# Ordering of the feed-forward block's first product copy against the last reads of the residual ring

A Trainium2 kernel in raw Bass, reviewed for correctness before it was run.

## The reference

~~~python
import math
import jax, jax.numpy as jnp
from jax import lax
import numpy as np
D_MODEL = 2048
BATCH = 1
SEQ = 512
DEPTH = 1
DEC_BATCH = 1
DEC_SEQ = 32
PAST_LEN = 1024
CHUNK = 64
Q_BLOCK = 128
D_MIX = D_MODEL
ATT_WIDTH = D_MIX // 2
ML_WIDTH = D_MIX - ATT_WIDTH
ATT_HEADS = 8
ATT_DV = ATT_WIDTH // ATT_HEADS
ATT_DQK = ATT_DV // 2
ML_HEADS = 8
ML_DK = ML_WIDTH // ML_HEADS
ML_DV = ML_WIDTH // ML_HEADS
CONV_W = 4
D_FF = 4 * D_MODEL
EPS = 1e-6
N_IN = 3 * ATT_WIDTH + 4 * ML_WIDTH + 2 * ML_HEADS
kernel_name = 'hymba_diffattn_mlstm_stream_step'
def rms_norm(x, w):
    xf = x.astype(jnp.float32)
    y = xf * lax.rsqrt(jnp.mean(xf * xf, axis=-1, keepdims=True) + EPS)
    return (y * w.astype(jnp.float32)).astype(x.dtype)
def split_in(h):
    sizes = (ATT_WIDTH,) * 3 + (ML_WIDTH,) * 4 + (ML_HEADS,) * 2
    cuts = [int(c) for c in np.cumsum(sizes)[:-1]]
    return jnp.split(h, cuts, axis=-1)
def causal_conv(u, buf, w, b):
    L = u.shape[1]
    full = jnp.concatenate([buf.astype(u.dtype), u], axis=1)
    acc = b
    for j in range(CONV_W):
        acc = acc + full[:, j:j + L] * w[j]
    return jax.nn.silu(acc), full[:, L:]
def diff_attn_block(q, k, v, lam, mask):
    s = jnp.einsum('bqhcd,bkhcd->bhcqk', q.astype(jnp.float32), k.astype(jnp.float32)) * (ATT_DQK ** -0.5)
    if mask is not None:
        s = jnp.where(mask, s, -jnp.inf)
    p = jax.nn.softmax(s, axis=-1)
    a = p[:, :, 0] - lam * p[:, :, 1]
    return jnp.einsum('bhqk,bkhd->bqhd', a, v.astype(jnp.float32)).astype(v.dtype)
def diff_attn_prompt(q, k, v, lam):
    B, L = q.shape[0], q.shape[1]
    nb = L // Q_BLOCK
    qb = jnp.moveaxis(q.reshape(B, nb, Q_BLOCK, ATT_HEADS, 2, ATT_DQK), 1, 0)
    key_chunk = jnp.arange(L) // CHUNK
    def body(args):
        i, qi = args
        q_chunk = (i * Q_BLOCK + jnp.arange(Q_BLOCK)) // CHUNK
        mask = key_chunk[None, :] <= q_chunk[:, None]
        return diff_attn_block(qi, k, v, lam, mask)
    out = lax.map(body, (jnp.arange(nb), qb))
    return jnp.moveaxis(out, 0, 1).reshape(B, L, ATT_HEADS, ATT_DV)
def mlstm_chunk(carry, inp):
    C, n, m = carry
    q, k, v, ig, lf = inp
    L = q.shape[2]
    b = jnp.cumsum(lf, axis=-1)
    causal = jnp.tril(jnp.ones((L, L), dtype=bool))
    log_d = jnp.where(causal, b[..., :, None] - b[..., None, :] + ig[..., None, :], -jnp.inf)
    log_inter = b + m[..., None]
    m_t = jnp.maximum(log_inter, jnp.max(log_d, axis=-1))
    d = jnp.exp(log_d - m_t[..., None])
    w_inter = jnp.exp(log_inter - m_t)
    qk = jnp.einsum('bhtd,bhsd->bhts', q, k) * d
    num = w_inter[..., None] * jnp.einsum('bhtd,bhde->bhte', q, C) + jnp.einsum('bhts,bhse->bhte', qk, v)
    den = w_inter * jnp.einsum('bhtd,bhd->bht', q, n) + jnp.sum(qk, axis=-1)
    h = num / jnp.maximum(jnp.abs(den), jnp.exp(-m_t))[..., None]
    m_new = m_t[..., -1]
    w_c = jnp.exp(b[..., -1] + m - m_new)
    w_s = jnp.exp(b[..., -1:] - b + ig - m_new[..., None])
    C_new = w_c[..., None, None] * C + jnp.einsum('bhs,bhsd,bhse->bhde', w_s, k, v)
    n_new = w_c[..., None] * n + jnp.einsum('bhs,bhsd->bhd', w_s, k)
    return (C_new, n_new, m_new), h
def mlstm_prompt(carry, q, k, v, ig, lf):
    B, H, L, _ = q.shape
    nc = L // CHUNK
    blk = lambda t: jnp.moveaxis(t.reshape(B, H, nc, CHUNK, *t.shape[3:]), 2, 0)
    carry, h = lax.scan(mlstm_chunk, carry, (blk(q), blk(k), blk(v), blk(ig), blk(lf)))
    return carry, jnp.moveaxis(h, 0, 2).reshape(B, H, L, ML_DV)
def heads(u):
    B, L, _ = u.shape
    return u.reshape(B, L, ML_HEADS, -1).transpose(0, 2, 1, 3).astype(jnp.float32)
def layer(x, l, p, past):
    B, L, _ = x.shape
    xn = rms_norm(x, p['norm1_w'])
    aq, ak, av, mq, mk, mv, mo, mi, mf = split_in(xn @ p['w_in'])
    q = rms_norm(aq.reshape(B, L, ATT_HEADS, 2, ATT_DQK), p['q_norm_w'])
    k = rms_norm(ak.reshape(B, L, ATT_HEADS, 2, ATT_DQK), p['k_norm_w'])
    v = av.reshape(B, L, ATT_HEADS, ATT_DV)
    lam_init = 0.8 - 0.6 * math.exp(-0.3 * l)
    lqk = p['lambda_qk'].astype(jnp.float32)
    lam = jnp.exp(jnp.sum(lqk[0] * lqk[1])) - jnp.exp(jnp.sum(lqk[2] * lqk[3])) + lam_init
    if past is None:
        att = diff_attn_prompt(q, k, v, lam)
        conv_buf = jnp.zeros((B, CONV_W - 1, 2 * ML_WIDTH), x.dtype)
        C0 = jnp.zeros((B, ML_HEADS, ML_DK, ML_DV), jnp.float32)
        n0 = jnp.zeros((B, ML_HEADS, ML_DK), jnp.float32)
        m0 = jnp.zeros((B, ML_HEADS), jnp.float32)
    else:
        k_cache, v_cache, C0, n0, m0, conv_buf = past
        k_all = jnp.concatenate([k_cache.reshape(B, -1, ATT_HEADS, 2, ATT_DQK).astype(k.dtype), k], axis=1)
        v_all = jnp.concatenate([v_cache.astype(v.dtype), v], axis=1)
        att = diff_attn_block(q, k_all, v_all, lam, None)
        C0 = C0.astype(jnp.float32)
        n0 = n0.astype(jnp.float32)
        m0 = m0.astype(jnp.float32)
    att = (rms_norm(att, p['att_norm_w']) * (1.0 - lam_init)).reshape(B, L, ATT_WIDTH).astype(x.dtype)
    qk_c, conv_new = causal_conv(jnp.concatenate([mq, mk], axis=-1), conv_buf, p['conv_w'], p['conv_b'])
    qh = heads(qk_c[..., :ML_WIDTH])
    kh = heads(qk_c[..., ML_WIDTH:]) * (ML_DK ** -0.5)
    vh = heads(mv)
    gates = (jnp.concatenate([mi, mf], axis=-1) + p['b_gates']).astype(jnp.float32)
    ig = gates[..., :ML_HEADS].transpose(0, 2, 1)
    lf = jax.nn.log_sigmoid(gates[..., ML_HEADS:]).transpose(0, 2, 1)
    if past is None:
        (C1, n1, m1), h = mlstm_prompt((C0, n0, m0), qh, kh, vh, ig, lf)
    else:
        (C1, n1, m1), h = mlstm_chunk((C0, n0, m0), (qh, kh, vh, ig, lf))
    h = h.transpose(0, 2, 1, 3)
    o = jax.nn.sigmoid(mo.astype(jnp.float32)).reshape(B, L, ML_HEADS, ML_DV)
    ml = (rms_norm(h, p['ml_norm_w']) * o).reshape(B, L, ML_WIDTH).astype(x.dtype)
    x = x + jnp.concatenate([att, ml], axis=-1) @ p['w_out']
    hn = rms_norm(x, p['norm2_w'])
    x = x + jnp.square(jax.nn.relu(hn @ p['w_up'])) @ p['w_down']
    return x, (k.reshape(B, L, ATT_HEADS, 2 * ATT_DQK), v, C1, n1, m1, conv_new)
def setup_inputs(seed: int = 0) -> dict:
    key = jax.random.key(seed)
    ks = jax.random.split(key, 24)
    nrm = lambda kk, shape, s: s * jax.random.normal(kk, shape, jnp.float32)
    b_gates = jnp.concatenate([nrm(ks[12], (DEPTH, ML_HEADS), 0.1),
                               3.0 + nrm(ks[13], (DEPTH, ML_HEADS), 0.1)], axis=-1)
    return {
        'x_prompt': nrm(ks[0], (BATCH, SEQ, D_MODEL), 1.0),
        'x_sample': nrm(ks[1], (DEC_BATCH, DEC_SEQ, D_MODEL), 1.0),
        'cache_k': nrm(ks[2], (DEPTH, DEC_BATCH, PAST_LEN, ATT_HEADS, 2 * ATT_DQK), 1.0),
        'cache_v': nrm(ks[3], (DEPTH, DEC_BATCH, PAST_LEN, ATT_HEADS, ATT_DV), 1.0),
        'state_C': nrm(ks[4], (DEPTH, DEC_BATCH, ML_HEADS, ML_DK, ML_DV), 0.1),
        'state_n': nrm(ks[5], (DEPTH, DEC_BATCH, ML_HEADS, ML_DK), 0.1),
        'state_m': nrm(ks[6], (DEPTH, DEC_BATCH, ML_HEADS), 0.5),
        'state_conv': nrm(ks[7], (DEPTH, DEC_BATCH, CONV_W - 1, 2 * ML_WIDTH), 1.0),
        'norm1_w': 1.0 + nrm(ks[8], (DEPTH, D_MODEL), 0.02),
        'w_in': nrm(ks[9], (DEPTH, D_MODEL, N_IN), D_MODEL ** -0.5),
        'conv_w': nrm(ks[10], (DEPTH, CONV_W, 2 * ML_WIDTH), CONV_W ** -0.5),
        'conv_b': nrm(ks[11], (DEPTH, 2 * ML_WIDTH), 0.02),
        'b_gates': b_gates,
        'q_norm_w': 1.0 + nrm(ks[14], (DEPTH, ATT_DQK), 0.02),
        'k_norm_w': 1.0 + nrm(ks[15], (DEPTH, ATT_DQK), 0.02),
        'lambda_qk': nrm(ks[16], (DEPTH, 4, ATT_DQK), 0.1),
        'att_norm_w': 1.0 + nrm(ks[17], (DEPTH, ATT_DV), 0.02),
        'ml_norm_w': 1.0 + nrm(ks[18], (DEPTH, ML_DV), 0.02),
        'w_out': nrm(ks[19], (DEPTH, D_MIX, D_MODEL), D_MIX ** -0.5),
        'norm2_w': 1.0 + nrm(ks[20], (DEPTH, D_MODEL), 0.02),
        'w_up': nrm(ks[21], (DEPTH, D_MODEL, D_FF), D_MODEL ** -0.5),
        'w_down': nrm(ks[22], (DEPTH, D_FF, D_MODEL), D_FF ** -0.5),
    }
def reference(x_prompt, x_sample, cache_k, cache_v, state_C, state_n, state_m, state_conv,
              norm1_w, w_in, conv_w, conv_b, b_gates, q_norm_w, k_norm_w, lambda_qk,
              att_norm_w, ml_norm_w, w_out, norm2_w, w_up, w_down):
    yp, ys = x_prompt, x_sample
    sp, ss = [], []
    for l in range(DEPTH):
        p = {'norm1_w': norm1_w[l], 'w_in': w_in[l], 'conv_w': conv_w[l], 'conv_b': conv_b[l],
             'b_gates': b_gates[l], 'q_norm_w': q_norm_w[l], 'k_norm_w': k_norm_w[l],
             'lambda_qk': lambda_qk[l], 'att_norm_w': att_norm_w[l], 'ml_norm_w': ml_norm_w[l],
             'w_out': w_out[l], 'norm2_w': norm2_w[l], 'w_up': w_up[l], 'w_down': w_down[l]}
        yp, st_p = layer(yp, l, p, None)
        ys, st_s = layer(ys, l, p, (cache_k[l], cache_v[l], state_C[l], state_n[l],
                                    state_m[l], state_conv[l]))
        sp.append(st_p)
        ss.append(st_s)
    k_prompt, v_prompt, C_prompt, n_prompt, m_prompt, conv_prompt = [jnp.stack([s[i] for s in sp]) for i in range(6)]
    k_sample, v_sample, C_sample, n_sample, m_sample, conv_sample = [jnp.stack([s[i] for s in ss]) for i in range(6)]
    return (yp, ys, k_prompt, v_prompt, C_prompt, n_prompt, m_prompt, conv_prompt,
            k_sample, v_sample, C_sample, n_sample, m_sample, conv_sample)
_drawn_inputs = setup_inputs
def setup_inputs(seed=0):
    import zlib
    import numpy as np
    out = dict(_drawn_inputs(seed))
    spreads = {}
    factors = {'q_norm_w': 5.559,
     'k_norm_w': 3.015,
     'att_norm_w': 5.625,
     'ml_norm_w': 8.0,
     'norm2_w': 3.427}
    for name, (base, spread) in spreads.items():
        noise = np.random.default_rng([zlib.crc32(name.encode()), seed]).standard_normal(out[name].shape)
        drawn = base * np.exp(spread * noise) if base else spread * noise
        out[name] = __import__('jax').numpy.asarray(drawn.astype(out[name].dtype))
    for name, factor in factors.items():
        out[name] = (out[name] * factor).astype(out[name].dtype)
    return out
~~~

## The kernel before

This version failed with a data race:

~~~text
RaceCondition: Single-core race (core 0)
WRITE(y_first) without proper synchronization with prior op READ(x2_ring) which is Activation instruction #902, but this WRITE is only synchronized with Activation instructions through #900.
Prior Instruction I-8565 : ACT Activation wait:S[x_acc]>=29 out=[dt.float32@tmp0_set:[[544, 128], [1, 544]]] in=[dt.float32@x2_ring_set:[[1632, 128], [1, 544]], 0, 1, 0] func=ActivationFunctionType.Square  update:S[x_sq]++1
Current Instruction I-8578 : ACT Activation wait:S[x2_stored0]>=64 out=[dt.float32@y_first_set:[[272, 128], [1, 272]]] in=[dt.float32@psum_set:[[4096, 128], [1, 272]], 0, 1, 0] func=ActivationFunctionType.Copy  update:S[y_copied]++1
~~~

Parts that the change does not touch are left out, as marked.

~~~python
from contextlib import ExitStack
import concourse.bass as bass
from concourse import mybir
D_MODEL, SEQ, DEC, PAST = 2048, 512, 32, 1024
HEADS, DK, DQK = 8, 128, 64
D_FF = 4 * D_MODEL
CONV_W = 4
EPS = 1e-6
LAM_INIT = 0.2
P = 128
T = SEQ + DEC
HB = T // 2
KT = D_MODEL // P
NCH = SEQ // P
PER_HEAD = 7
MK, MQ, K_, Q_, V_, MV, MO = range(7)
ROUNDS = HEADS * PER_HEAD
HALF = KT // 2
PAIRS = D_FF // P // 2
OUT_PAIRS = KT // 2
STEPS = 2 * PAIRS
EARLY = KT - 2
TWICE = 10
OUT_ORDER = ([(g, kk, kk == 0, kk == EARLY - 1) for g in range(TWICE) for kk in range(EARLY)]
             + [(g, kk, kk == 0, kk == KT - 1) for g in range(TWICE, KT) for kk in range(KT)]
             + [(KT + g, kk, kk == EARLY, kk == KT - 1) for g in range(TWICE) for kk in range(EARLY, KT)])
OUT_MAIN = (len(OUT_ORDER) - TWICE * (KT - EARLY)) // 4
OUT_SHIFT = 4
OUT_ENDS = [[g for i, (g, _, _, end) in enumerate(OUT_ORDER) if end and i // 4 == r] for r in range(4 * KT)]
U_GATES = 0
U_HEAD = 1
U_OUT = U_HEAD + ROUNDS
U_END = U_OUT + KT
QW = 4 * P
QUARTERS = 4 * U_END
PAD = CONV_W - 1
UW = T + 2 * PAD
CW = UW - PAD
CS = SEQ + PAD
SPLIT = [t for h in range(HEADS) for t in (h, HEADS + h)]
OUT_TILE = [8, 9, 10, 11, 12, 0, 1, 2, 3, 4, 5, 6, 13, 14, 7, 15]
# ... lines 42 to 44 left out
OFF = [0, 128, 384, 768]
AW = 1280
SAMPLE_KQ = 256 + P
ATO = {0: 0, 1: 512, 3: 896, 2: 1024}
SB = (PAST + DEC) // 3
BIG = 1e30
LN_MAX = 2.0 ** 63
GR = 40
S_N1 = 0
S_N2 = S_N1 + KT
S_CW = S_N2 + KT
S_CB = S_CW + 2 * HEADS * CONV_W
S_QN = S_CB + 2 * HEADS
S_KN = S_QN + 1
S_AN = S_KN + 1
S_MN = S_AN + 1
S_BG = S_MN + 1
S_M0 = S_BG + 1
S_SC = S_M0 + 1
S_LQ = S_SC + 2 * HEADS * PAD
S_ALL = S_LQ + 4 * DQK
ACT_LINKS = 7
N_CONSTS = 23
BETWEEN = (2, 5, 9, 13)
DVE_LINKS = 21
A11, A12, A21, A22 = range(4)
S_1, S_2, S_3 = range(3)
SLOT = (0, 1, 2, 0, 1, 3, 2)
PLACE = (0, 1, 3, 4, 5, 2, 6)
FREE_AFTER = (-3, -2, 0, 1, 2, -1, 3)
LO_AT = (2, 3, 4, 5, 6, 0, 1)
BW = HALF * P
FIRST_LOAD = 35
FIRST_SUM = {39: 0, 40: 1, 45: 2}
FIRST_HI = {39: 0, 41: 1, 42: 5, 43: 2}
FIRST_LO = {41: 0, 42: 1, 43: 5, 44: 2}
F_BYTES = 2 * 7 * HALF * HB * 4
# ... lines 82 to 94 left out
def build(nc, xT, wstream, wpairs, smalls, kcT, vc, c0, yT, k_out, v_out, st_out, m_out, conv_out):
    f32, f32r, bf16 = mybir.dt.float32, mybir.dt.float32r, mybir.dt.bfloat16
    ALU, ACT, AX = mybir.AluOpType, mybir.ActivationFunctionType, mybir.AxisListType
    ctx = ExitStack()
    with ctx:
        def sb(name, shape, dt=f32):
            return ctx.enter_context(nc.sbuf_tensor(name, shape, dt))
        def sem(name):
            return ctx.enter_context(nc.semaphore(name))
# ... lines 104 to 109 left out
        with nc.sbuf_tensor("res", [P, KT, T], f32) as res:
            pass
        hid = sb("hid", [P, 2, 8, HB])
        with nc.sbuf_tensor("form_raw", [P, 7, HALF, HB], f32) as form_raw:
            pass
        with (nc.sbuf_tensor("forms_lo", [P, 7, HALF, HB], f32r) as forms_lo,
              nc.sbuf_tensor("forms_hi", [P, 7, HALF, HB], f32r) as forms_hi):
            pass
        with nc.sbuf_tensor("under_t2", [P, 11, HALF, HB], f32):
            with nc.sbuf_tensor("t2_raw", [P, HALF, HB], f32) as t2_raw:
                pass
        with nc.sbuf_tensor("under_forms", [P, F_BYTES // 4], f32):
            with (nc.sbuf_tensor("wa", [P, 4, BW], f32) as wa, nc.sbuf_tensor("ws", [P, 3, BW], f32) as ws,
                  nc.sbuf_tensor("wp_hi", [P, 4, BW], f32r) as wp_hi, nc.sbuf_tensor("wp_lo", [P, 4, BW], f32r) as wp_lo,
                  nc.sbuf_tensor("x2_ring", [P, 3, T], f32) as x2_ring):
                pass
            with (nc.sbuf_tensor("under_ring", [P, 15 * BW], f32), nc.sbuf_tensor("y_first", [P, HB], f32) as y_first, nc.sbuf_tensor("x_first", [P, HB], f32) as x_first,
                  nc.sbuf_tensor("cbuf", [P, 2, 2, HB], f32) as cbuf):
# ... lines 128 to 134 left out
        with nc.sbuf_tensor("sq_lo", [P, 2, T], f32r) as sq_lo:
# ... lines 136 to 138 left out
        psum = ctx.enter_context(nc.psum_tensor("psum", [P, 8, 512], f32))
# ... lines 140 to 151 left out
        hid_dram = nc.dram_tensor("hidden_forms", [PAIRS, P, 7, HB], f32, kind="Internal").ap()
        rows_dram = nc.dram_tensor("gate_rows", [3, HEADS, T], f32, kind="Internal").ap()
# ... lines 154 to 158 left out
        x_loaded = [sem(f"x_loaded{i}") for i in range(8)]
        x_hi, x_sq, x_lo, x_acc = sem("x_hi"), sem("x_sq"), sem("x_lo"), sem("x_acc")
        norm_done, rstd_ready, acc_clear = sem("norm_done"), sem("rstd_ready"), sem("acc_clear")
        stored = sem("stored")
# ... lines 163 to 167 left out
        with phase_a:
            def sa(name, shape, dt=f32):
                return phase_a.enter_context(nc.sbuf_tensor(name, shape, dt))
# ... lines 171 to 179 left out
            with nc.sbuf_tensor("big_r", [P, 3, AW], f32r) as big_r:
# ... lines 181 to 335 left out
            def _(pool):
# ... lines 337 to 415 left out
                for j in range(KT):
                    if j == 0:
                        pool.wait_ge(acc_clear, 1)
                    if j < X2_FIRST:
                        t = X2_ORDER[j]
                        pool.wait_ge(out_taken, U_OUT + TWICE + j + 1)
                        pool.dma_start(yT[:, t, :], res[:, t, :]).then_inc(x_tile_moved[t], 16)
                    pool.wait_ge(x_sq, KT + j + 1)
                    nc.gpsimd.tensor_tensor(acc[:], acc[:], tmp[j % 3][:], ALU.add).then_inc(x_acc, 1)
                    pool.wait_ge(x_acc, KT + j + 1)
# ... lines 426 to 692 left out
            def _(act):
# ... lines 694 to 713 left out
                def x_square(k):
                    if k >= 4:
                        act.wait_ge(x_acc, k - 3)
                    nc.scalar.activation(squares[k % 4][:], res[:, k, :], ACT.Square).then_inc(x_sq, 1)
                act.dma_start(sm[:], smalls).then_inc(smalls_loaded, 16)
                for i in range(2):
# ... lines 720 to 800 left out
                        nc.scalar.activation(v_aug[:, 0:NCH, 0:DK], pp[:, 2, :].rearrange("p (c d) -> p c d", c=NCH), ACT.Copy)
                        nc.scalar.activation(v_tok[0:DEC, NCH, :], pp[0:DEC, 3, 0:P], ACT.Copy)
                        nc.scalar.activation(v_aug[0:DEC, NCH, 0:DK], pp[0:DEC, 3, 2 * P:3 * P], ACT.Copy)
                        nc.scalar.activation(kw_tok[0:DEC, NCH, :], pp[0:DEC, 3, P:2 * P], ACT.Copy,
                                             scale=ws_col[0:DEC, NCH, bass.ds(p.v, 1)]).then_inc(tok_act, 1)
                    def decay_exps():
                        act.wait_ge(decay_sum, (p + 1).v)
                        for c in range(NCH):
                            nc.scalar.activation(decay[:, c * P:(c + 1) * P], decay[:, c * P:(c + 1) * P], ACT.Exp,
                                                 scale=-1.0, bias=g_col[:, c, bass.ds(p.v, 1)])
                        nc.scalar.activation(decay[0:DEC, SEQ:T], decay[0:DEC, SEQ:T], ACT.Exp, scale=-1.0,
                                             bias=g_col[0:DEC, NCH, bass.ds(p.v, 1)]).then_inc(decay_ready, 1)
                    def soft(m):
                        def stage():
                            if m == 0:
                                decay_exps()
                            act.wait_ge(max_ready, (p * 2 + (m + 1)).v)
                            for i in range(NCH):
                                w = (i + 1) * P
                                last = nc.scalar.activation(prob[m][:, OFF[i]:OFF[i] + w], pp[:, i, 0:w], ACT.Exp,
                                                            bias=neg_max[:, m, i:i + 1], accum_out=sums[:, m, i:i + 1])
                            last.then_inc(probs_ready, 1)
                        return stage
                    def s5():
                        act.wait_ge(at_done, (p + 1).v)
                        nc.scalar.activation(at[:, 0:1024], flat(pp[:, 0:2, :]), ACT.Copy).then_inc(at_ready, 1)
                    def s6():
                        act.wait_ge(pv_done, (p + 1).v)
                        nc.scalar.activation(att_T[:, 0:SEQ], pp[:, 0, :], ACT.Copy).then_inc(att_ready, 1)
                    def s7():
                        act.wait_ge(den_ready, (p + 1).v)
                        nc.scalar.activation(den_hi, den, ACT.Copy).then_inc(den_hi_ready, 1)
                        act.wait_ge(s_max_ready, (p + 1).v)
                        nc.scalar.activation(s_prob.rearrange("p (b n) -> p b n", b=3), pp[0:64, 0:3, 0:SB], ACT.Exp, bias=s_max[:],
                                             accum_out=s_sum[:]).then_inc(s_exp_ready, 1)
                    def s8():
                        act.wait_ge(h_done, (p + 1).v)
                        nc.scalar.activation(two(tmp[2][:]), pp[:, 2:4, 0:HB], ACT.Abs).then_inc(den_abs, 1)
                        act.wait_ge(h_ready, (p + 1).v)
                        nc.scalar.activation(tmp[0][:], tmp[3][:], ACT.Square)
                        nc.scalar.activation(sq_hi, tmp[3][:], ACT.Square).then_inc(h_sq, 1)
                        act.wait_ge(out_taken, (p * PER_HEAD + (U_HEAD + PER_HEAD)).v)
                        nc.scalar.activation(mo_T[:], mo_T[:], ACT.Exp, scale=-1.0).then_inc(o_exp, 1)
                    def s9():
                        act.wait_ge(s_pt_done, (p + 1).v)
                        nc.scalar.activation(s_pt[:, 0:512], pp[:, 2, :], ACT.Copy)
                        nc.scalar.activation(s_pt[0:DEC, 512:576], pp[0:DEC, 3, 0:64], ACT.Copy).then_inc(s_pt_ready, 1)
                        inverse(mo_T[:], o_den, (p + 1).v, o_sig)
                    def s10():
                        act.wait_ge(s_pv_done, (p + 1).v)
                        nc.scalar.activation(s_out, pp[0:64, 2, 0:DK], ACT.Copy).then_inc(s_out_ready, 1)
                        own(nc.scalar.activation(two(tmp[0][:]), pp[:, 0:2, 0:HB], ACT.Ln, scale=1.0 / DK, bias=eps_ap))
                        nc.scalar.activation(tmp[0][:], tmp[0][:], ACT.Exp, scale=-0.5).then_inc(ml_rstd, 1)
                    def s11():
                        act.wait_ge(comb_done, (p + 1).v)
                        own(nc.scalar.activation(att_T[:, SEQ:T], pp[:, 3, 0:DEC], ACT.Copy))
                        nc.scalar.activation(tmp[1][:], att_T, ACT.Square)
                        nc.scalar.activation(sq_hi, att_T, ACT.Square).then_inc(att_sq, 1)
                    def s12():
                        act.wait_ge(att_ms_done, (p + 1).v)
                        own(nc.scalar.activation(two(tmp[1][:]), pp[:, 0:2, 0:HB], ACT.Ln, scale=1.0 / DK, bias=eps_ap))
                        nc.scalar.activation(tmp[1][:], tmp[1][:], ACT.Exp, scale=-0.5).then_inc(att_rstd, 1)
                        assert k_self[0] == ACT_LINKS, k_self
                    return [s0, s0b, s1, s2, soft(0), soft(1), s5, s6, s7, s8, s9, s10, s11, s12]
                def unit(u, pieces=(None, None), begun=False):
                    q = u * 4
                    if not begun:
                        split(q + 3)
                        if pieces[0]:
                            pieces[0]()
                        split(q + 4)
                    split(q + 5)
                    if pieces[1]:
                        pieces[1]()
                    split(q + 6)
                def prologue(h):
                    for n_ in range(PER_HEAD):
                        if n_:
                            unit(Step(U_HEAD + n_), {1: (None, first_rstd), 2: (gates_exp_stage, None),
                                                     3: (gates_weights_stage, None)}.get(n_, (None, None)))
                        if n_ == 5:
                            act.wait_ge(cols_done, 1)
                            nc.scalar.activation(flat(g_col[:, 0:NCH, :]), pp[:, 0, 0:32], ACT.Copy)
                            nc.scalar.activation(g_col[0:DEC, NCH, :], pp[0:DEC, 0, 32:40], ACT.Copy)
                            nc.scalar.activation(flat(ws_col[:, 0:NCH, :]), pp[:, 1, 0:32], ACT.Copy)
                            nc.scalar.activation(ws_col[0:DEC, NCH, :], pp[0:DEC, 1, 32:40], ACT.Copy).then_inc(cols_ready, 1)
                    act.wait_ge(rows_stored, 48)
                def both(h, p):
                    stages = post(p)
                    for n_ in range(PER_HEAD):
                        if n_ == 0:
                            act.wait_ge(out_taken, (h * PER_HEAD + (U_HEAD - 1)).v)
                        unit(h * PER_HEAD + (U_HEAD + n_), pieces=stages[2 * n_:2 * n_ + 2])
                def scale(j):
                    t = X2_ORDER[j]
                    if j < X2_FIRST:
                        act.wait_ge(x_tile_moved[t], 32)
                    else:
                        act.wait_ge(out_taken, U_OUT + TWICE + j + 1)
                    nc.scalar.activation(res[:, t, :], res[:, t, :] if j < X2_FIRST else x2_ring[:, j % 3, :], ACT.Copy,
                                         scale=sm[:, S_N2 + t:S_N2 + t + 1]).then_inc(xs_ready, 1)
                def square_x2(j):
                    t = X2_ORDER[j]
                    act.wait_ge(out_taken, U_OUT + TWICE + j + 1)
                    if j >= 3:
                        act.wait_ge(x_acc, KT + j - 2)
                    nc.scalar.activation(tmp[j % 3][:], res[:, t, :] if j < X2_FIRST else x2_ring[:, j % 3, :], ACT.Square
                                         ).then_inc(x_sq, 1)
                def wp_split(p, i):
                    src, done, value = ((wa[:, A11, :], wa_loaded[A11], 16), (ws[:, S_2, :], s2_ready, 1),
                                        (ws[:, S_1, :], s1_ready, 1), (ws[:, S_3, :], s3_ready, 1),
                                        (wa[:, A12, :], wa_loaded[A12], 16), (wa[:, A22, :], wa_loaded[A22], 16),
                                        (ws[:, S_2, :], s4_ready, 1))[i]
                    act.wait_ge(done, ((p + 1) * value).v)
                    if not (p.reg is None and p.first == 0 and i in (0, 1, 2, 5)):
                        act.wait_ge(product_done, (p * 7 + FREE_AFTER[i]).v)
                    nc.scalar.activation(wp_hi[:, SLOT[i], :], src, ACT.Copy).then_inc(wp_hi_ready, 1)
                def split_mix(n_):
                    t = SPLIT[n_]
                    if n_ < EARLY:
                        act.wait_ge(quarter_done, 4 * U_OUT - 3 + t // 4)
                    act.wait_ge(mix_ready, 2 * (t % HEADS) + 1 + (t < HEADS))
                    nc.scalar.activation(act_hi[:, t, :], res[:, t, :], ACT.Copy).then_inc(mix_hi, 1)
                head_steps(act, prologue, both)
                stages = post(Step(HEADS - 1))
                for n_ in range(EARLY):
                    split_mix(n_)
                    if n_ == 3:
                        split(Step(4 * U_OUT + 3))
                act.wait_ge(out_taken, U_OUT - 1)
                for r in range(4 * KT):
                    if 0 < r <= OUT_MAIN:
                        split(Step(4 * U_OUT + r + 3))
                    if OUT_MAIN <= r < 4 * KT - 1:
                        split(Step(4 * U_OUT + r + 4))
                    i, odd = divmod(r - OUT_SHIFT, 2)
                    if not odd and 0 <= i < len(stages) and stages[i]:
                        stages[i]()
                    if r == OUT_SHIFT + 2 * len(stages) - 1:
                        for n_ in range(EARLY, KT):
                            split_mix(n_)
                    if r == FIRST_LOAD:
                        act.wait_ge(stored, 32)
                        act.wait_ge(kv_stored, 32 * HEADS)
                        act.wait_ge(st_stored, 16 * HEADS)
                        for b in (A22, A21, A11, A12):
                            act.dma_start(wa[:, b, :], wpairs[b, 0]).then_inc(wa_loaded[b], 16)
                    if r in FIRST_HI:
                        wp_split(Step(0), FIRST_HI[r])
                    tiles = [g - TWICE for g in OUT_ENDS[r] if g >= TWICE]
                    if r == 4 * KT - 1:
                        break
                    if tiles and tiles[0] < X2_FIRST:
                        for j in tiles:
                            square_x2(j)
                            if j >= 2:
                                scale(j - 2)
                            if j == X2_FIRST - 1:
                                scale(j - 1)
                                scale(j)
                    else:
                        for j in tiles:
                            scale(j)
                        for j in tiles:
                            square_x2(j)
                def x_form(i, part=None):
                    if part is not None:
                        ks = slice(4 * part, 4 * part + 4)
                        src = {0: res[:, HALF:, 0:HB], 1: t2_raw, 4: res[:, 0:HALF, 0:HB], 6: res[:, 0:HALF, HB:T]}.get(i)
                        src = form_lo_raw(i)[:, ks, :] if src is None else src[:, ks, :]
                        nc.scalar.activation(form_hi(i)[:, ks, :], src, ACT.Copy).then_inc(form_hi_ready, 1)
                        return
                    if i in (1, 2, 3, 4):
                        act.wait_ge(x_term, {2: 1, 1: 2, 3: 3, 4: 4}[i])
                    if i == 5:
                        act.wait_ge(x_acc, 2 * KT)
                        act.wait_ge(norm_done, 2)
                    for part in range(2):
                        x_form(i, part)
                def hidden_form(i):
                    act.wait_ge(form_loaded[i % 4], 16 * (i // 4 + 1))
                    for part in range(2):
                        ks = slice(4 * part, 4 * part + 4)
                        nc.scalar.activation(form_hi(i)[:, ks, :], form_lo_raw(i)[:, ks, :], ACT.Copy
                                             ).then_inc(form_hi_ready, 1)
                def square(p, e, slot, done, count):
                    if not (p.reg is None and p.first < 2):
                        b = p.mod(2)
                        act.wait_ge(hid_stored[b], (Step(p.first // 2, p.per // 2, p.reg) * 16).v)
                    act.wait_ge(done, count.v)
                    nc.scalar.activation(hid[:, p.mod(2), slot, :], e, ACT.Square).then_inc(squared, 1)
                def copy_y(p):
                    act.wait_ge(product_done, (p * 7 + 1).v)
                    if p.reg is None and p.first == 0:
                        act.wait_ge(x2_stored[0], 64)
                    else:
                        act.wait_ge(c21_done, p.v)
                    nc.scalar.activation(y_first[:], bank_y, ACT.Copy).then_inc(y_copied, 1)
                act.wait_ge(xs_ready, X2_TOP)
                act.wait_ge(quarter_done, 4 * U_END)
                x_form(0)
                for j in tiles:
                    scale(j)
                for j in tiles:
                    square_x2(j)
                act.wait_ge(xs_ready, KT)
                x_form(1)
                x_form(2)
                def up(p):
                    first, end = p.reg is None and p.first == 0, p.reg is None and p.first == PAIRS - 1
                    wp_split(p, 3)
                    copy_y(p)
                    if first:
                        rsqrt(rstd, pp[:, 0:2, 0:HB], D_MODEL, norm_done, 2, rstd_ready)
                    wp_split(p, 4)
                    if first:
                        x_form(3)
                        x_form(4)
                        x_form(5)
                        x_form(6)
                    wp_split(p, 6)
                    if end:
                        hidden_form(0)
                    wp_split(p + 1, 0)
                    if end:
                        hidden_form(1)
                    wp_split(p + 1, 1)
                    wp_split(p + 1, 5)
                    if first:
                        act.wait_ge(product_done, 7)
                    square(p, cbuf[:, 1, 1, :], 6, relu_ready, p * 3 + 1)
                    square(p, cbuf[:, 0, 0, :], 0, c11_done, p + 1)
                    if end:
                        hidden_form(2)
                    wp_split(p + 1, 2)
                    square(p, cbuf[:, 1, 0, :], 4, relu_ready, p * 3 + 2)
                    square(p, cbuf[:, 0, 1, :], 7, relu_ready, p * 3 + 3)
                    if end:
                        hidden_form(3)
                        hidden_form(4)
                up_pairs(act, up)
                def refill(t, part):
                    b, s, f = t.mod(2), t.mod(HALF), (slice(0, 3), slice(3, 5), slice(5, 7))[part]
                    act.wait_ge(product_done, ((t + PAIRS) * 7 + (3, 5, 7)[part]).v)
                    act.wait_ge(hid_loaded[b], (Step(t.first // 2 + 1, t.per // 2, t.reg) * 16).v)
                    nc.scalar.activation(forms_hi[:, f, s, :], hid[:, b, f, :], ACT.Copy
                                         ).then_inc(refill_hi, 1)
                def down(t):
                    first, end = t.reg is None and t.first == 0, t.reg is None and t.first == PAIRS - 1
                    p = t + PAIRS
                    wp_split(p, 3)
                    copy_y(p)
                    if first:
                        hidden_form(5)
                    wp_split(p, 4)
                    if first:
                        hidden_form(6)
                    else:
                        refill(t + (-1), 2)
                    wp_split(p, 6)
                    if not end:
                        refill(t, 0)
                        wp_split(p + 1, 0)
                        wp_split(p + 1, 1)
                        wp_split(p + 1, 5)
                        refill(t, 1)
                        wp_split(p + 1, 2)
                down_steps(act, down)
            @block.vector
            def _(dve):
                links = [0]
                def link(ins):
                    links[0] += 1
                    ins.then_inc(dve_self, 1)
                    dve.wait_ge(dve_self, links[0])
                def split(q):
                    if q.reg is None and q.first >= QUARTERS:
                        return
                    slot = q.mod(4)
                    dve.wait_ge(hi_ready, (q + 1).v)
                    nc.vector.tensor_tensor(w_lo[:, slot, :], w_raw[:, slot, :], w_hi[:, slot, :].bitcast(f32),
                                            ALU.subtract).then_inc(lo_ready, 1)
                def x_tile(k):
                    dve.wait_ge(x_hi, k + 1)
                    nc.vector.scalar_tensor_tensor(out=act_lo[:, k, :], in0=res[:, k, :], scalar=sm[:, S_N1 + k:S_N1 + k + 1],
                                                   in1=act_hi[:, k, :].bitcast(f32), op0=ALU.mult, op1=ALU.subtract
                                                   ).then_inc(x_lo, 1)
                def x_add(k):
                    dve.wait_ge(x_sq, k + 1)
                    nc.vector.tensor_tensor(acc[:], acc[:], squares[k % 4][:], ALU.add).then_inc(x_acc, 1)
                    dve.wait_ge(x_acc, k + 1)
                for k in range(KT):
                    if k % 4 == 0:
                        split(Step(k // 4))
                    x_tile(k)
                split(Step(4))
                split(Step(5))
                dve.wait_ge(consts_ready, N_CONSTS)
                for k in range(KT):
                    x_add(k)
                    if k in BETWEEN:
                        split(Step(6 + BETWEEN.index(k)))
                split(Step(10))
                dve.wait_ge(smalls_loaded, 16)
                link(nc.vector.tensor_scalar(qn8[:], sm[:, S_QN:S_QN + 1], DQK ** -0.5, None, ALU.mult))
                link(nc.vector.tensor_scalar(an8[:], sm[:, S_AN:S_AN + 1], 1.0 - LAM_INIT, None, ALU.mult))
                lq = sm[:, S_LQ:S_ALL].rearrange("p (a b d) -> p a b d", a=2, b=2)
                link(nc.vector.tensor_tensor(lam_p, lq[:, :, 0, :], lq[:, :, 1, :], ALU.mult))
                nc.vector.reduce_sum(lam4[:, 0:2], lam_p, axis=AX.X).then_inc(lam_sum, 1)
                dve.wait_ge(lam_exp, 1)
                link(nc.vector.scalar_tensor_tensor(out=neg_lam[:], in0=lam4[:, 3:4], scalar=-LAM_INIT, in1=lam4[:, 2:3],
                                                    op0=ALU.add, op1=ALU.subtract))
                link(nc.vector.tensor_copy(lam_sel[32:64, :], neg_lam[32:64, :]))
                def gates_evac():
                    dve.wait_ge(rstd_ready, 1)
                    nc.vector.tensor_tensor(two(gates[0][0:GR, :]), group(3)[0:GR], two(rstd[0:GR, :]), ALU.mult).then_inc(out_taken, 1)
                    dve.wait_ge(out_taken, 1)
                    nc.vector.tensor_scalar(gates[1][0:HEADS, :], gates[0][32:GR, :], sm[32:GR, S_BG:S_BG + 1], None,
                                            ALU.add).then_inc(gates_raw, 1)
                    link(nc.vector.tensor_scalar(gates[0][0:HEADS, :], gates[0][0:HEADS, :], sm[0:HEADS, S_BG:S_BG + 1], None, ALU.add))
                def gates_scan_stage():
                    z, b, g, M, m = (gates[i][0:HEADS, :] for i in (1, 3, 0, 4, 5))
                    dve.wait_ge(gates_lf, 1)
                    link(nc.vector.scalar_tensor_tensor(out=z, in0=z, scalar=0.0, in1=gates[2][0:HEADS, :],
                                                        op0=ALU.min, op1=ALU.subtract))
                    for c in range(NCH + 1):
                        lo, hi = c * P, min(T, (c + 1) * P)
                        last = nc.vector.tensor_tensor_scan(out=b[:, lo:hi], data0=z[:, lo:hi], data1=zero_row[:, lo:hi],
                                                            initial=0.0, op0=ALU.add, op1=ALU.add)
                    link(last)
                def gates_max_stage():
                    z, b, g, M, m = (gates[i][0:HEADS, :] for i in (1, 3, 0, 4, 5))
                    link(nc.vector.tensor_tensor(g, g, b, ALU.subtract))
                    for c in range(NCH + 1):
                        lo, hi = c * P, min(T, (c + 1) * P)
                        prev = 0.0 if c == 0 else (m[:, lo - 1:lo] if c < NCH else sm[0:HEADS, S_M0:S_M0 + 1])
                        link(nc.vector.tensor_tensor_scan(out=M[:, lo:hi], data0=g[:, lo:hi], data1=g[:, lo:hi],
                                                          initial=prev, op0=ALU.max, op1=ALU.max))
                        link(nc.vector.tensor_tensor(m[:, lo:hi], b[:, lo:hi], M[:, lo:hi], ALU.add))
                        nc.vector.tensor_scalar(nm_end[:, c:c + 1], M[:, hi - 1:hi], -1.0, None, ALU.mult)
                    nc.vector.tensor_copy(m_end[:, 0:1], m[:, SEQ - 1:SEQ])
                    nc.vector.tensor_copy(m_end[:, 1:2], m[:, T - 1:T]).then_inc(gates_scan, 1)
                OUTS = {K_: k_raw, Q_: q_raw, V_: v_T, MV: mv_T, MO: mo_T}
                def evac(h, n_):
                    u = h * PER_HEAD + (U_HEAD + n_)
                    src = group(u.mod(2))
                    if n_ in (MK, MQ) and not (h.reg is None and h.first == 0):
                        dve.wait_ge(conv_ready, (h * 2).v)
                    if n_ == K_ and not (h.reg is None and h.first == 0):
                        dve.wait_ge(qk_lo, h.v)
                    dve.wait_ge(quarter_done, (u * 4 + 4).v)
                    if n_ == V_ and not (h.reg is None and h.first == 0):
                        dve.wait_ge(kv_stored, (h * 32).v)
                    if n_ in OUTS:
                        nc.vector.tensor_tensor(two(OUTS[n_][:]), src, two(rstd[:]), ALU.mult).then_inc(out_taken, 1)
                        return
                    dst, tile = (mk_u, HEADS) if n_ == MK else (mq_u, 0)
                    c = bass.ds((h + tile).v, 1)
                    nc.vector.tensor_copy(dst[:, CS:CS + PAD], sm[:, S_SC:S_LQ].rearrange("p (c j) -> p c j", j=PAD)[:, c, :]
                                          .rearrange("p a j -> p (a j)"))
                    nc.vector.tensor_tensor(dst[:, PAD:PAD + HB], src[:, 0, :], rstd[:, 0:HB], ALU.mult)
                    nc.vector.tensor_tensor(dst[:, PAD + HB:CS], src[:, 1, 0:SEQ - HB], rstd[:, HB:SEQ], ALU.mult)
                    nc.vector.tensor_tensor(dst[:, CS + PAD:UW], src[:, 1, SEQ - HB:HB], rstd[:, SEQ:T], ALU.mult).then_inc(out_taken, 1)
                def post(p):
                    k_links = [0]
                    def own(ins):
                        k_links[0] += 1
                        ins.then_inc(post_dve, 1)
                        dve.wait_ge(post_dve, (p * DVE_LINKS + k_links[0]).v)
                    def conv(u, out, tile):
                        wcol = sm[:, S_CW:S_CB].rearrange("p (c j) -> p c j", j=CONV_W)
                        for j in range(CONV_W):
                            w = wcol[:, bass.ds((p + tile).v, 1), j:j + 1].rearrange("p a j -> p (a j)")
                            if j == 0:
                                own(nc.vector.tensor_scalar(out[:], u[:, 0:CW], w, sm[:, bass.ds((p + (tile + S_CB)).v, 1)],
                                                            ALU.mult, ALU.add))
                            else:
                                i = nc.vector.scalar_tensor_tensor(out=out[:], in0=u[:, j:j + CW], scalar=w, in1=out[:],
                                                                   op0=ALU.mult, op1=ALU.add)
                                if j < CONV_W - 1:
                                    own(i)
                                else:
                                    i.then_inc(conv_ready, 1)
                        c = bass.ds((p + tile).v, 1)
                        nc.vector.tensor_copy(conv_sb[:, c, 0, :].rearrange("p a j -> p (a j)"), u[:, SEQ:CS])
                        nc.vector.tensor_copy(conv_sb[:, c, 1, :].rearrange("p a j -> p (a j)"), u[:, UW - PAD:UW])
                    def s0():
                        dve.wait_ge(out_taken, (p * PER_HEAD + (U_HEAD + PER_HEAD)).v)
                        conv(mk_u, mk_T, HEADS)
                        conv(mq_u, mq_T, 0)
                        dve.wait_ge(sq_ready, (p + 1).v)
# ... lines 1192 to 1387 left out
                for r in range(4 * KT):
# ... lines 1389 to 1397 left out
                    for g in OUT_ENDS[r]:
# ... lines 1399 to 1405 left out
                        if j >= X2_FIRST + 3:
                            dve.wait_ge(x2_stored[j % 3], 16 * ((j - X2_FIRST) // 3))
                            dve.wait_ge(x_sq, KT + j - 2)
                        nc.vector.tensor_tensor(two(x2_ring[:, j % 3, :] if g >= KT else res[:, t, :]), group(out_slot(g)),
                                                two(res[:, t, :]), ALU.add).then_inc(out_taken, 1)
# ... lines 1411 to 1548 left out
def kernel(x_prompt, x_sample, cache_k, cache_v, state_C, state_n, state_m, state_conv,
# ... lines 1550 to 1605 left out
    def given(name, a):
        arrays[name] = np.ascontiguousarray(a)
        return nc.dram_tensor(name, a.shape, f32, kind="ExternalInput").ap()
    def wanted(name, shape):
        return nc.dram_tensor(name, shape, f32, kind="ExternalOutput").ap()
# ... lines 1611 to 1627 left out
~~~

## The change

The feed-forward buffers `y_first`, `x_first` and `cbuf` reuse the SBUF bytes of `x2_ring`, which carries the last residual tiles through scaling, squaring and storing. The first `copy_y` already waits for the stores from ring slot 0. The change makes it also wait until all the Square activations of the second norm have completed, through `x_sq`. Later pairs keep their existing wait on `c21_done`.

~~~diff
--- before.py
+++ after.py
@@ -992,8 +992,9 @@
                 def copy_y(p):
                     act.wait_ge(product_done, (p * 7 + 1).v)
                     if p.reg is None and p.first == 0:
                         act.wait_ge(x2_stored[0], 64)
+                        act.wait_ge(x_sq, 2 * KT)
                     else:
                         act.wait_ge(c21_done, p.v)
                     nc.scalar.activation(y_first[:], bank_y, ACT.Copy).then_inc(y_copied, 1)
                 act.wait_ge(xs_ready, X2_TOP)
~~~

## The check

The check is the build for the chip, then a run in the instruction-level simulator with its race detector on. The run must end, and the outputs must be finite and agree with the reference within bounds. The ways it can end:

A. it passes
B. a data race: two accesses to the same memory (SBUF, PSUM or DRAM) that nothing orders, a PSUM bank conflict among them
C. a semaphore race: a wait that different increments can meet, or an increment or clear that is not ordered with a wait and can change what the wait sees
D. deadlock or hang: instructions wait on each other for ever, whether the build finds the cycle, the simulator stops, or the run times out
E. NaN or inf turns up in an output or on the way
F. wrong values: finite, but they differ from the reference by more than the check allows
G. a read of memory that was never written or still holds another tile's data, or an access out of bounds
H. the build refuses the kernel: no space, an operand or instruction that the hardware rules do not allow, or a check of the builder such as low-precision accumulation
I. the chip stops the program with an error

## The review, before the run

**The overlay.** `under_ring` spans 15·BW, the total of `wa`, `ws`, `wp_hi` and `wp_lo` (4+3+4+4). `y_first` therefore starts where `x2_ring` starts. With T = 544 and HB = 272, `y_first` and `x_first` are the two halves of ring slot 0. `cbuf` (1088 elements) covers slots 1 and 2.

**Who touches slot 0.** Ring tiles have `g >= KT`, and g = TWICE + j, so j runs 6..15. Slot 0 holds j = 6, 9, 12 and 15, four stores, so `act.wait_ge(x2_stored[0], 64)` waits for the full total. The DVE add that wrote j = 15 is covered because ACT waited on `out_taken` before reading it. The remaining accesses are ACT's own `scale(15)` and `square_x2(15)`.

**Why the old version raced.** `OUT_ORDER` has 140+96+20 = 256 entries. The last row ends g = 24 and 25, so the final `tiles` are j = 14 and 15. ACT issues scale 14, scale 15, square 14, square 15. `act.wait_ge(xs_ready, KT)` covers only through scale 15, which fits #900. Square 15 is #902 (its `x_acc>=29` is 16+15-2).
- `product_done >= 1` does not help, because product 0 needs `x_form(0)`, which precedes those squares.

**Count of the new wait.** `x_square` raises `x_sq` 16 times; DVE's `x_add` loop consumes all 16. `square_x2` raises it once for each j = 0..15. The total is 32 = `2 * KT`, and the last increment is on #902 itself. No later shown ACT instruction reads `x2_ring`. The reported pair is therefore ordered.

**Deadlock.** The awaited increments come from ACT instructions issued earlier in the same stream. Square 15 needs only `out_taken` and `x_acc >= 29`, which pool supplies from squares up to j = 12. Nothing there depends on `copy_y`, so no cycle is added.

**Semaphore race.** In the shown code only ACT increments `x_sq`, it is never cleared, and 32 is its final value. The branch is taken only for the unrolled p = 0; the looped pairs and all of `down` go to the `c21_done` branch.

**Siblings with the same weakness.** `x_first` and `cbuf` also lie on the ring, so they must follow squares 13 to 15.
- Their writers are in parts not shown. `copy_y` is ACT's only PSUM evacuation of a product, pool cannot read PSUM, and so DVE is the likely writer.
- `SLOT` and `FREE_AFTER` show that products run in index order. Product 1 needs `x_form(1)`, issued after square 15, so a write behind `product_done >= 2` inherits that order through PE.
- DVE must also be ordered after the stores: 64 on slot 0, 48 on each of slots 1 and 2. That could not be seen.

**`hid` over `res`.** `hid` covers the lower eight tiles of `res`. The first `square` follows `act.wait_ge(product_done, 7)`, which is after every form has been consumed.

**Form slots.** `t2_raw` is at index 11, which is place 4 of `forms_hi`. If `form_hi` follows `PLACE`, `x_form(3)` writes there after `x_form(1)` read it. Whoever raises `x_term` to 3 is hidden. `x_form(5)` waits for both `x_acc` at 2·KT and `norm_done`, so `tmp` reuse looks deliberate.

**Numerics, shapes and space.** These are unchanged. The added instruction is one wait, with no new tensor and no arithmetic.

**Least trust.** The earlier run stopped at the first pair's `copy_y`, so nothing after it is proven for this layout. The weakest places are the hidden first writes of `x_first` and `cbuf`, and the form written over `t2_raw`. A second race of the same family is the main alternative.

Chances: A 0.60, B 0.26, C 0.02, D 0.03, E 0.01, F 0.05, G 0.02, H 0.005, I 0.005.

Forecast: A.

## The result

The version passed the check. It also gave the right result on a Trainium2 chip.

## Why

**The reported pair.** The earlier version failed on `WRITE(y_first)` against `READ(x2_ring)`. The tool names the read as Activation #902, a `Square` behind `S[x_acc]>=29`, and says the write was synchronized with Activation only through #900.

The read counts out exactly. `act.wait_ge(x_acc, KT + j - 2)` gives 29 only at j = 15, and 15 % 3 = 0, so it reads ring slot 0. `y_first` is the first half of that slot, because `under_ring` spans the same 15·BW as `wa`, `ws`, `wp_hi` and `wp_lo`.

**Why the old waits missed it.** After the last row, ACT issues the remaining `scale(j)` calls and then `square_x2(j)` for j = 14 and 15.
- `act.wait_ge(xs_ready, KT)` counts scales only, and the last scale is two instructions before the last square. That fits the tool's #900 and #902.
- `act.wait_ge(x2_stored[0], 64)` covers the four stores from slot 0 (j = 6, 9, 12, 15), not the Square.
- `product_done` at 1 rests on `x_form(0)`, which is issued before those squares.
- `x_form(5)` does wait for `x_acc` at `2 * KT`, but it is issued after `copy_y`.

**Why the new wait closes it.** `act.wait_ge(x_sq, 2 * KT)` asks for 32. `x_square` raises `x_sq` 16 times and `square_x2` raises it 16 times. The 32nd increment sits on the j = 15 Square, the instruction the tool named. The passing run confirms that nothing is left unordered there.

**Small slips, none of them run.** A threshold of 31 would be met by the j = 14 Square and leave the same pair open. A threshold of 33 would never be met. Sixteen less on `x2_stored[0]` would leave one store from slot 0 unordered against the write.

**No cycle.** The squares stand before `copy_y` in ACT's code, so all 32 increments come from instructions already issued. The j = 15 Square needs `x_acc` at 29, which is 16 adds in the first norm and Pool's adds for j = 0 to 12. Pool's add for j = 12 waits for `x_sq` at 29, given by the j = 12 Square. None of this depends on `y_copied`.

**Other trips.** The wait stands in the branch `p.reg is None and p.first == 0`. In `down`, p = t + `PAIRS`, so that branch is not taken, and later pairs keep `act.wait_ge(c21_done, p.v)`.

**Neighbours on the ring.** `x_first` fills the other half of slot 0 and `cbuf` covers slots 1 and 2. The pass shows that their first writes are ordered in the checked run. A write that waits for `y_copied`, or for a product that needs `x_form(1)`, would inherit order after the j = 15 Square: `copy_y` now waits for that Square, and `x_form(1)` has a later place on ACT, where the tool's "through #900" counts a completed instruction as covering the earlier ones for whoever waits on it. Which of these the writers use is not settled.

**`hid` and `tmp`.** `hid` covers the lower eight tiles of `res`, and the first `square` is held by `act.wait_ge(product_done, 7)`. `x_form(5)` waits for the last sum and for `norm_done`.

**Not settled.** No run with the new wait removed and everything else equal is shown beyond the earlier version itself, so the margins elsewhere are unknown. That the reuse of the bytes of `t2_raw` is ordered is known only through the pass; whether `x_term` does it is not shown.

## On a chip

The chip run gave the right result, so nothing is left open for that run; it does not show that the older, unordered write would have changed a value there. The Trainium skill's page "VectorE: DVE Perf Modes" reports stale data when a Vector instruction reads what the previous one wrote with no semaphore between them, but that is a read after a write; for a ScalarE write after a ScalarE read, as here, nothing shown measures the chip.

## The review in hindsight

The forecast was right. The step that decided it was the count: "The total is 32 = `2 * KT`, and the last increment is on #902 itself." It tied the threshold to the very instruction in the tool message. It also explained through `xs_ready` why the old order ended at #900.

The deadlock was closed the same way, by showing that every awaited increment comes from ACT code issued before `copy_y` and that Pool's adds do not depend on it.

The review gave 0.26 to a data race, and named the first writes of `x_first` and `cbuf`, and the form written over `t2_raw`, as the weakest places. The pass shows that the first writes of `x_first` and `cbuf`, and the write of the form over `t2_raw`, were ordered in the checked run. Its route for `x_first` and `cbuf`, through `x_form(1)` and a wait on product 1, is consistent with the pass but is not proven to be the one the code uses. No real flaw stands out.

## What to carry to other kernels

When one buffer is laid over another, list every last access to the old bytes by kind: here each write into the ring, each store, each read for scaling, each read for squaring. Check, for each new buffer, that some wait in front of its first write covers each kind; here the store count and the scale count were both complete and the Square was still unordered. An earlier place in the same engine's code was not accepted as order by the race detector. For the added wait, count all increments over the whole kernel, and see that the last one it needs sits on the access that must finish, or on a later compute instruction of the same engine.
